# A change to a kernel

A Trainium2 kernel in raw Bass. Each change is traced through the code before it is run; then its result is given, and at the end why.

## The inputs

From the reference program:

~~~python
D_MODEL = 1024
BATCH = 1
SEQ = 256
DEPTH = 1
MIX_WIDTH = D_MODEL
MLA_WIDTH = MIX_WIDTH // 2
RET_WIDTH = MIX_WIDTH - MLA_WIDTH
MLA_HEADS = 4
MLA_NOPE_DIM = 128
MLA_ROPE_DIM = 64
MLA_QK_DIM = MLA_NOPE_DIM + MLA_ROPE_DIM
MLA_V_DIM = MLA_WIDTH // MLA_HEADS
MLA_Q_RANK = 256
MLA_KV_RANK = 128
Q_BLOCK = 128
RET_HEADS = 4
RET_HEAD_DIM = RET_WIDTH // RET_HEADS
RET_CHUNK = 128
MEM_TOKENS = 256
CROSS_HEADS = 4
CROSS_HEAD_DIM = D_MODEL // CROSS_HEADS
N_GROUPS = 4
EXPERTS_PER_GROUP = 8
N_EXPERTS = N_GROUPS * EXPERTS_PER_GROUP
TOP_K = 2
EXPERT_FF = 256
ROPE_BASE = 10000.0
EPS = 1e-6
NEG_INF = -1e30
IN_SPLITS = (MLA_Q_RANK, MLA_KV_RANK, MLA_ROPE_DIM, RET_WIDTH, RET_WIDTH, RET_WIDTH, RET_WIDTH)
IN_COLS = sum(IN_SPLITS)
D_RNN = D_MODEL
RG_HEADS = 4
RG_BLOCK = D_RNN // RG_HEADS
RG_C = 8.0
CONV4_WIDTH = 4
D_CONV = D_MODEL
CONV3_WIDTH = 3
D_FF = ((8 * D_MODEL + 3 * 256 - 1) // (3 * 256)) * 256
PLE_DIM = 256
W_IN = sum(IN_SPLITS_2)
def setup_inputs(seed=0):
    out = dict(first_inputs(seed))
    for name, value in second_inputs(seed + 1).items():
        if name != "x":
            out[name + "_2"] = value
    return out
def setup_inputs(seed=0):
    import zlib
    import numpy as np
    out = dict(_drawn_inputs(seed))
    spreads = {}
    factors = {'mla_q_norm_g': 7.698,
     'mla_kv_norm_g': 8.0,
     'mla_q_qk_g': 8.0,
     'mla_k_qk_g': 8.0,
     'ret_gn_g': 12.741,
     'cross_norm_g': 8.0,
     'mem_norm_g': 4.609,
     'cross_q_qk_g': 4.7,
     'cross_k_qk_g': 5.085,
     'b_rg_r_2': 200.0,
     'b_rg_i_2': 200.0,
     'g_ple_2': 200.0,
     'moe_norm_g': 8.0,
     'router_b_group': 8.0,
     'router_b_expert': 8.0,
     'g_mix_2': 8.0,
     'conv4_b_2': 64.0,
     'w_rg_r_2': 64.0,
     'w_rg_i_2': 38.0,
     'lru_lambda_2': 50.064,
     'g_ffn_2': 47.667,
     'p_2': 8.0,
     'conv4_w_2': 8.0,
     'w_ple_gate_2': 8.0,
     'w_ple_2': 8.0}
    for name, (base, spread) in spreads.items():
        noise = np.random.default_rng([zlib.crc32(name.encode()), seed]).standard_normal(out[name].shape)
        drawn = base * np.exp(spread * noise) if base else spread * noise
        out[name] = __import__('jax').numpy.asarray(drawn.astype(out[name].dtype))
    for name, factor in factors.items():
        out[name] = (out[name] * factor).astype(out[name].dtype)
    return out
~~~

## The kernel

This version passes the check below. Parts that the changes do not touch are left out, as marked.

~~~python
from contextlib import ExitStack
import numpy as np
import concourse.bass as bass
from concourse import mybir
F32 = mybir.dt.float32
F32R = mybir.dt.float32r
I32 = mybir.dt.int32
ALU = mybir.AluOpType
ACT = mybir.ActivationFunctionType
AX = mybir.AxisListType.X
P = 128
D = 1024
T = 2
KD = D // P
EPS = 1e-6
SLOT = 2048
RING = 3
# ... lines 18 to 20 left out
GROUPS, PER_GROUP = 4, 8
EXPERTS = GROUPS * PER_GROUP
FF = 256
D_FF = 2816
STEPS_FFN = D_FF // FF
STRIP = 32
QUAD = P // STRIP
QUADS = EXPERTS // QUAD
QUAD_UNITS = 3 * QUAD
# ... lines 30 to 35 left out
def constants():
    ident = np.eye(P, dtype=np.float32)
# ... lines 38 to 48 left out
    first = np.broadcast_to(np.arange(PER_GROUP, 0, -1), (P, PER_GROUP))
    earlier = np.triu(np.ones((P, P)), 1)
# ... lines 51 to 66 left out
def program(nc, a, out, ctx):
    def sb(name, shape, dt=F32):
        return ctx.enter_context(nc.sbuf_tensor(name, shape, dt))
    sems = {}
    def sem(name):
        if name not in sems:
            sems[name] = ctx.enter_context(nc.semaphore(name))
        return sems[name]
    bank = [ctx.enter_context(nc.psum_tensor(f"bank{b}", [P, 512], F32)) for b in range(8)]
# ... lines 76 to 79 left out
    stage = sb("stage", [P, RING, SLOT])
    split_memory, (w_hi, w_lo) = parts(("w_hi", [P, RING, SLOT], F32R), ("w_lo", [P, RING, SLOT], F32R))
# ... lines 82 to 84 left out
    zeros, ones, before_it = (sb(n, [P, P], F32R) for n in ("zeros", "ones", "before_it"))
    xs = sb("xs", [P, T, D])
# ... lines 87 to 94 left out
    slot_of = sb("slot_of", [P, T, P])
# ... lines 96 to 101 left out
    ident = const[:, 0:P]
# ... lines 103 to 107 left out
    earlier, place_numbers = const[:, at_tables:at_tables + P], const[:, at_tables + P:]
    slot_numbers = place_numbers[:, 0:P]
    norm_g = sb("norm_g", [P, 7, KD])
    ret_g = sb("ret_g", [P, HEADS])
    MEM_G, ATTN_G, CROSS_G, MOE_G, MIX_G, FFN_G, PLE_G, RET_G = range(8)
    def gain_of(gain, k):
        return ret_g[:, k - HEADS:k - HEADS + 1] if gain == RET_G else norm_g[:, gain, k:k + 1]
    gather_g = sb("gather_g", [P, KD])
# ... lines 116 to 146 left out
    hidden = sb("hidden", [P, T, FF])
# ... lines 148 to 159 left out
        at = taken[0]
# ... lines 161 to 190 left out
    c_scores = share1.rearrange("p (t h m) -> p t h m", t=T, h=HEADS)
# ... lines 192 to 197 stand in the diff
    xpad = rb("xpad", [P, 2, 259])
# ... lines 199 to 207 left out
    recurrent_memory.close()
# ... lines 209 to 215 stand in the diff
    chosen = eb("chosen", [P, T * EXPERTS], F32R)
    hot_rank = eb("hot_rank", [P, T, EXPERTS])
    counts = eb("counts", [P, EXPERTS])
    token_gates = eb("token_gates", [P, T, EXPERTS, 2])
    slot_gates = eb("slot_gates", [P, QUADS, 2])
    left_gates = eb("left_gates", [P, T, EXPERTS])
    x_sums, gate_scale = eb("x_sums", [P, T, 2]), eb("gate_scale", [P, T])
    over_n, over_i = eb("over_n", [P, 2]), eb("over_i", [P, 2], I32)
    eb("unused2", [P, 198])
# ... lines 225 to 231 stand in the diff
        return w.rearrange("(k p) n -> p k n", k=KD)[:, 4 * h:4 * h + 4, c0:c0 + n], 4 * n
    w_in, w_kv = a["w_in"][0], a["cross_w_kv"][0]
    before = []
# ... lines 235 to 246 left out
    U_OUT = len(before)
    U_CQ, U_CO = U_OUT + 4, U_OUT + 8
# ... lines 249 to 251 left out
    U_MOE = len(before)
    U_HEADS = U_MOE
    HEAD_GROUPS = (0, 1, 3, 4, None, 2, None, 5, 6)
    RX, GELU, C_CONV, X_CONV, RG_R, B_CONV, RG_I, G_R, G_C = range(9)
    UNITS_HEAD = len(HEAD_GROUPS)
    U_OUT2 = U_HEADS + UNITS_HEAD * HEADS
    U_FFN = U_OUT2 + 4
    FFN_BASE = U_FFN
    U_GATE = FFN_BASE + 3 * STEPS_FFN
    U_END = U_GATE + 4
# ... lines 262 to 276 left out
    class Stream:
# ... lines 278 to 287 left out
        def landings(self, u, per, i, pairs_only=False):
            n = 16 * self.uses(u, pairs_only)
            return i * (16 * self.uses(u + per, pairs_only) - n) + n if per and u + per < len(self.places) else n
        def last_in_slot(self, u):
            return max((v for v in range(u) if self.places[v] == self.places[u]), default=None)
    main = Stream([u % RING for u in range(U_END)], swiglu_pairs(FFN_BASE, STEPS_FFN))
    hi_ready, lo_ready, unit_done = main.hi_ready, main.lo_ready, main.unit_done
# ... lines 295 to 297 left out
    def load_unit(sp, src, cols, u0, st=main):
        slot_free(sp, st, u0)
        s = st.places[u0]
        dst = st.slot(u0)[:, 0:cols]
        if len(src.shape) == 3:
            dst = dst.rearrange("p (k n) -> p k n", k=src.shape[1])
        sp.dma_start(dst, src).then_inc(st.landed[s], 16)
    def load_both(sp, gate, up, u0, st=main):
# ... lines 306 to 308 left out
        for dst, src, landed in ((st.slot(u0)[:, 0:half], gate, st.landed), (st.slot(u0)[:, half:SLOT], up, st.up_landed)):
# ... lines 310 to 318 left out
    def chunk_of(v, c):
        return v.rearrange("p (k n) -> p k n", k=2)[:, :, 512 * c:512 * c + 512]
    def split_hi(act, cols, u0, per=0, i=0, st=main):
        s, src = u0 % RING, st.slot(u0)
        act.wait_ge(st.landed[st.places[u0]], st.landings(u0, per, i))
        if u0 >= RING:
            act.wait_ge(st.unit_done, count(u0 - RING + 1, per, i))
        if u0 in st.pairs:
            nc.scalar.activation(beside(w_hi, s, 0), of_both(st, u0, 0), ACT.Copy).then_inc(st.half_ready, 1)
            act.wait_ge(st.up_landed[st.places[u0]], st.landings(u0, per, i, pairs_only=True))
            nc.scalar.activation(beside(w_hi, s, 1), of_both(st, u0, 1), ACT.Copy).then_inc(st.hi_ready, 1)
            return
        half = cols // 2
        nc.scalar.activation(w_hi[:, s, 0:half], src[:, 0:half], ACT.Copy).then_inc(st.half_ready, 1)
        nc.scalar.activation(w_hi[:, s, half:cols], src[:, half:cols], ACT.Copy).then_inc(st.hi_ready, 1)
    def split_lo(dve, cols, u0, per=0, i=0, st=main):
        s, src = u0 % RING, st.slot(u0)
        half = cols // 2
        if u0 in st.pairs:
            dve.wait_ge(st.half_ready, count(u0 + 1, per, i))
            nc.vector.tensor_tensor(beside(w_lo, s, 0), of_both(st, u0, 0), beside(w_hi, s, 0).bitcast(F32), ALU.subtract)
            dve.wait_ge(st.hi_ready, count(u0 + 1, per, i))
            nc.vector.tensor_tensor(beside(w_lo, s, 1), of_both(st, u0, 1), beside(w_hi, s, 1).bitcast(F32),
                                    ALU.subtract).then_inc(st.lo_ready, 1)
            return
        dve.wait_ge(st.half_ready, count(u0 + 1, per, i))
        nc.vector.tensor_tensor(w_lo[:, s, 0:half], src[:, 0:half], w_hi[:, s, 0:half].bitcast(F32), ALU.subtract)
        dve.wait_ge(st.hi_ready, count(u0 + 1, per, i))
        nc.vector.tensor_tensor(w_lo[:, s, half:cols], src[:, half:cols], w_hi[:, s, half:cols].bitcast(F32),
                                ALU.subtract).then_inc(st.lo_ready, 1)
# ... lines 349 to 353 left out
        at = slice(half * n, half * n + half)
# ... lines 355 to 360 left out
        at = slice(half * n, half * n + half)
        dve.wait_ge(st.hi_ready if n else st.half_ready, u0 + 1)
        ins = nc.vector.tensor_tensor(w_lo[:, s, at], st.slot(u0)[:, at], w_hi[:, s, at].bitcast(F32), ALU.subtract)
# ... lines 364 to 369 left out
    quarter_signal = (sem("quarter_hi"), main.half_ready, sem("quarter_hi"), main.hi_ready)
    def quarter_hi(u0, q):
        at = quarter(u0, q)
        nc.scalar.activation(w_hi[at], stage[at], ACT.Copy).then_inc(quarter_signal[q], 1)
    def quarter_hi_ready(eng, u0, q):
        eng.wait_ge(quarter_signal[q], (2 * u0 + 1, u0 + 1, 2 * u0 + 2, u0 + 1)[q])
    def quarter_lo(dve, u0, q):
        at = quarter(u0, q)
        quarter_hi_ready(dve, u0, q)
        nc.vector.tensor_tensor(w_lo[at], stage[at], w_hi[at].bitcast(F32), ALU.subtract)\
# ... lines 380 to 387 stand in the diff
        return i % QUAD_UNITS // QUAD
# ... lines 389 to 396 stand in the diff
    def unit_read(eng, i):
        eng.wait_ge(sem(UNITS_DONE[kind_of(i)]), (2 if kind_of(i) == 2 else 1) * QUAD * (i // QUAD_UNITS + 1))
# ... lines 399 to 411 left out
    where, b = {}, 7
    for name in products:
        name, b = name if isinstance(name, tuple) else (name, 4 + (b + 1) % 4)
        where[name] = b, sum(at == b for at, _ in where.values())
# ... lines 416 to 422 left out
    def fills(ins, name):
        ins.then_inc(filled[where[name][0] - 4], 1)
    def product(eng, name):
        b, g = where[name]
        eng.wait_ge(filled[b - 4], g + 1)
        return bank[b]
    def frees(ins, name):
        ins.then_inc(freed[where[name][0] - 4], 1)
    def been_read(eng, name):
        b, g = where[name]
        eng.wait_ge(freed[b - 4], g + 1)
# ... lines 434 to 478 left out
    NORMS = ("mem", "attn", "crossq", "moe", "mix", "ffn", "ple", "final")
    ROW_SUMS = ("kc", "lat", "k", "q", "qc")
    ROW_ROOTS = ("kc", "lat", "k", "gn", "q", "qc")
    def nth(names, name):
        return names.index(name) + 1
# ... lines 484 to 488 left out
    def high_ready(eng, name, n):
        eng.wait_ge(sem("xT_hi"), 4 * TURNED.index(name) + nth(TURN_ORDER.get(name, range(4)), n))
    def at_k(name, k):
        return (k + 4) % KD if name in SHIFTED else k
    def copy_half(eng, name, j, dst, scale):
        b = product(eng, name)
        return nc.scalar.activation(dst, b[:, 256 * j:256 * j + 256], ACT.Copy, scale=scale)
# ... lines 496 to 501 stand in the diff
        eng.wait_ge(sem("over_known"), 1)
        return eng.value_load(over_i[0:1, 0:1], min_val=0, max_val=1)
    def routing(dve, then):
        tt, ts, stt = nc.vector.tensor_tensor, nc.vector.tensor_scalar, nc.vector.scalar_tensor_tensor
# ... lines 506 to 523 left out
        equal, hot1, weights, hot1_mine = (field(n) for n in range(4))
# ... lines 525 to 555 left out
        def differences():
# ... lines 557 to 559 left out
            tt(by_row(flat_of(diffs)), by_row(flat_of(logits)), across(best_logit), ALU.subtract).then_inc(sem("route_diffs"), 1)
        def number_slots():
            dve.wait_ge(sem("experts_chosen"), 1)
# ... lines 563 to 569 stand in the diff
                .then_inc(sem("slots_filled"), 1)
        def scale_gates():
            dve.wait_ge(sem("norm_half"), nth(NORMS, "moe"))
            then(tt(gate_scale[:], half_rstd[:], rstd[:], ALU.mult))
        def weigh():
# ... lines 575 to 586 left out
            then(tt(group_sum, group_sum, gate_scale[:], ALU.mult))
# ... lines 588 to 594 stand in the diff
        return choose, differences, number_slots, keep_counts, fill_slots, scale_gates, weigh, count_overflow
    END_FIRST, END_SECOND = slice(512, 768), slice(768, D)
    def store(eng, t, at):
        eng.dma_start(out[0].rearrange("(t p) d -> p t d", p=P)[:, t, at], embed[:, t, at]).then_inc(sem("stored"), 16)
    block = ctx.enter_context(nc.Block())
    @block.sync
    def _(sp):
        def memory(c):
            at = slice(512 * c, 512 * c + 512)
            sp.dma_start(xs[:, :, at], a["mem"][0].rearrange("(t p) d -> p t d", p=P)[:, :, at]).then_inc(sem(f"mem_loaded{c}"), 16)
        def first_unit(k, n, landed):
            sp.dma_start(stage[:, 0, 512 * k:512 * (k + n)].rearrange("p (k n) -> p k n", k=n), before[0][0][:, k:k + n])\
                .then_inc(landed, 16)
        def expert(w, k):
            return a[w][0].rearrange("e (p k) n -> e p (k n)", k=k)
# ... lines 610 to 616 stand in the diff
        first_unit(1, 1, main.up_landed[1])
        first_unit(2, 2, main.up_landed[0])
        load_unit(sp, *before[1], 1)
        load_unit(sp, *before[2], 2)
        sp.dma_start(x[:], a["x"][0].rearrange("(t p) d -> p t d", p=P)).then_inc(sem("x_loaded"), 16)
        for u in range(3, U_MOE):
            load_unit(sp, *before[u], u)
# ... lines 624 to 630 stand in the diff
                load_both(sp, *both_of(e, half), u0, st)
# ... lines 632 to 638 left out
            for i in range(steps - 1):
# ... lines 640 to 685 stand in the diff
        down2 = a["w_down_2"][0].rearrange("(c p k) n -> c p (k n)", k=2, p=P)
        swiglu_loads(lambda c, half: [gu2[:, 4 * half:4 * half + 4, w, bass.ds(c * FF, FF)] for w in range(2)],
                     lambda c: down2[bass.ds(c, 1)].rearrange("c p n -> p (c n)"), FFN_BASE, STEPS_FFN)
        for n, unit in enumerate(last):
            load_unit(sp, *unit, U_GATE + n)
        for n, (t, at) in enumerate(((0, slice(0, 512)), (0, slice(512, D)), (1, slice(0, 512)), (1, END_SECOND))):
# ... lines 692 to 696 left out
        nc.gpsimd.memset(one_col[:], 1.0).then_inc(sem("ones_set"), 1)
        pool.wait_ge(sem("x_loaded"), 16)
        for dst, src in small_loads:
# ... lines 700 to 704 left out
        ins.then_inc(sem("ones_set"), 1)
# ... lines 706 to 710 left out
    def _(act):
        for dst, src in first_loads:
# ... lines 713 to 723 left out
        def root(dst, src, inverse_ready, n=1):
# ... lines 725 to 731 left out
            nc.scalar.activation(junk[:, 0], src[:, 0], ACT.Square, accum_out=sums[:, 0:1]).then_inc(sem("norm_sums"), 1)
# ... lines 733 to 760 left out
        def copy_to(dst, name, rows=P, **kw):
# ... lines 762 to 767 left out
        act.wait_ge(sem("ones_set"), 1)
# ... lines 769 to 842 left out
        def wide_copy(c, u, dst, name=None):
# ... lines 844 to 869 left out
        def keys_values(w, dst, chunks=range(2)):
# ... lines 871 to 985 left out
        frees(copy_to(p_turned[:], "pT"), "pT")
        splits_to(U_CO + 4)
# ... lines 988 to 1000 stand in the diff
        act.wait_ge(sem("biased_ready"), 1)
# ... lines 1002 to 1007 stand in the diff
        def swiglu(name, base, steps, scale_of):
            def tanhs(e):
                act.wait_ge(unit_done, up_done(base, e))
                for t in range(T):
                    nc.scalar.activation(silu_t[:, t], columns_bank(e, t)[:, 0:FF], ACT.Tanh, scale=scale_of(t)).then_inc(sem(name + "_tanh"), 1)
            def high(e, to=aT_hi):
                act.wait_ge(sem(name + "_turned"), e + 1)
                nc.scalar.activation(flat3(to[:, 0:2]), bank[6][:, :], ACT.Copy).then_inc(sem(name + "_aT_hi"), 1)
# ... lines 1016 to 1030 left out
        def expert_quad(q):
# ... lines 1032 to 1038 left out
            nc.scalar.activation(hiddenT[:].rearrange("p k s -> p (k s)"), bank[7][:, 0:2 * P], ACT.Copy).then_inc(sem("hidden_copied"), 1)
            for c in range(2):
                act.wait_ge(sem("downs_done"), QUAD * (2 * q + c + 1))
                nc.scalar.activation(y_hi[:, c], bank[4 + c][:, :], ACT.Copy).then_inc(sem("expert_y_hi"), 1)
        def embed_copies(t):
            for c in range(2):
                act.wait_ge(sem("embed_filled"), 2 * t + c + 1)
                nc.scalar.activation(embed[:, t, 512 * c:512 * c + 512], bank[EMBED_BANKS[c]][:, :], ACT.Copy).then_inc(sem("embed_copied"), 1)
        for q in range(QUADS):
            if q == QUADS - 1:
                over_flag = overflow(act)
            expert_quad(q)
# ... lines 1051 to 1062 stand in the diff
                for t in range(T):
                    nc.scalar.activation(silu_t[:, t], bank[4 + t][:, 0:FF], ACT.Tanh, scale=half_rstd[:, t:t + 1]).then_inc(sem("over_tanh"), 1)
# ... lines 1065 to 1077 stand in the diff
        mix_squares(1, 1).then_inc(sem("norm_sums"), 1)
        warm_up(ACT.Sqrt)
        roots("mix")
        act.wait_ge(sem("ups_done"), QUAD * QUADS)
        split_hi(act, SLOT, U_HEADS + C_CONV)
        with act.Fori(0, HEADS) as h:
            def unit(j):
                split_hi(act, 512 if j in (RG_R, RG_I) else SLOT, U_HEADS + j, UNITS_HEAD, h)
            def done(j):
                act.wait_ge(unit_done, h * UNITS_HEAD + (U_HEADS + j + 1))
            def blocks(b):
# ... lines 1089 to 1152 left out
            nc.scalar.activation(ple_gate[:, t, at], x[:, t, at], ACT.Square, accum_out=total).then_inc(sem("norm_sums"), 1)
# ... lines 1154 to 1166 left out
        act.wait_ge(sem("norm_sums"), len(NORMS) + 3)
# ... lines 1168 to 1173 left out
        nc.scalar.activation(last, last, ACT.Copy, scale=inverse[:, 1:2]).then_inc(sem("result_half"), 1)
# ... lines 1175 to 1177 left out
    def _(dve):
# ... lines 1179 to 1181 left out
            ins.then_inc(sem("dve_chain"), 1)
            dve.wait_ge(sem("dve_chain"), chain[0])
# ... lines 1184 to 1188 left out
        tt, ts, stt = nc.vector.tensor_tensor, nc.vector.tensor_scalar, nc.vector.scalar_tensor_tensor
# ... lines 1190 to 1220 left out
        def rope(src, dst, lo, hi, ta, tb, heads=HEADS):
# ... lines 1222 to 1490 left out
            tt(dst, dst, pair(C_CO + 1)[t][:, :], ALU.add).then_inc(sem("x_cross"), 1)
            dve.wait_ge(sem("x_cross"), 2 + t)
# ... lines 1493 to 1502 left out
        tt(sums[:], x_sums[:, :, 0], x_sums[:, :, 1], ALU.add).then_inc(sem("norm_sums"), 1)
# ... lines 1504 to 1553 left out
        def expert_quad(q):
# ... lines 1555 to 1560 left out
            stt(hidden[:, 0], bank[6][:, FF:2 * FF], slot_gates[:, q, 0:1], silu_g[:, 0], ALU.mult, ALU.mult).then_inc(sem("expert_hidden"), 1)
            if q < QUADS - 1:
                gather_scaled(q + 1)
            for c in range(2):
                dve.wait_ge(sem("expert_y_hi"), 2 * q + c + 1)
                tt(y_lo[:, c], bank[4 + c][:, :], y_hi[:, c].bitcast(F32), ALU.subtract).then_inc(sem("expert_y_lo"), 1)
        def add_returned(returned, signal):
            for n in range(4):
                dve.wait_ge(sem(returned), n + 1)
                dst = x[:, n % 2, 512 * (n // 2):512 * (n // 2) + 512]
                tt(dst, dst, bank[n][:, :], ALU.add).then_inc(sem(signal), 1)
        for q in range(QUADS):
# ... lines 1573 to 1585 stand in the diff
                    dve.wait_ge(sem("over_tanh"), e * 2 + (t + 1))
                    stt(silu_g[:, t], silu_t[:, t], 1.0, bank[4 + t][:, 0:FF], ALU.add, ALU.mult).then_inc(sem("over_silu"), 1)
                for t in range(T):
                    dve.wait_ge(sem("over_silu"), e * 2 + (t + 1))
                    stt(hidden[:, t], bank[4 + t][:, FF:2 * FF], left_gates[:, t, bass.ds(e, 1)], silu_g[:, t], ALU.mult, ALU.mult)\
# ... lines 1591 to 1598 stand in the diff
        inverse_of(inverse[:], sums[:], D, "norm_sums", nth(NORMS, "mix"), "norm_inverse")
        dve.wait_ge(sem("norm_rstd"), nth(NORMS, "mix"))
        nc.vector.tensor_copy(row_wide, rstd[:].unsqueeze(2).to_broadcast([P, T, P])).then_inc(sem("row_wide"), 1)
# ... lines 1602 to 1607 left out
        ins = tt(scale_row2, scale_row, scale_row, ALU.mult)
# ... lines 1609 to 1724 left out
            dve.wait_ge(sem("norm_sums"), len(NORMS) + 1)
# ... lines 1726 to 1737 left out
        end_squares(0, right, result_sums[:, 0, 1:2]).then_inc(sem("norm_sums"), 1)
# ... lines 1739 to 1741 left out
        for at in (left, right):
# ... lines 1743 to 1746 left out
        dve.wait_ge(sem("norm_sums"), len(NORMS) + 2)
# ... lines 1748 to 1750 left out
        end_squares(1, END_SECOND, end_sums[:, 1:2]).then_inc(sem("norm_sums"), 1)
# ... lines 1752 to 1759 left out
    def _(pe):
        mm = nc.tensor.matmul
# ... lines 1762 to 1773 left out
        def transpose(o, src):
            return nc.tensor.transpose(o, src, ident)
# ... lines 1776 to 1849 left out
        def turn(name, src, waits, pairs=range(4)):
            for s, n in waits:
                pe.wait_ge(sem(s), n)
            view = src[:].rearrange("p t (k q) -> p t k q", k=KD)
            for n in pairs:
                b = to_fill(pe, f"{name}{n}")
                for j in range(2):
                    for t in range(T):
                        ins = transpose(b[:, 256 * j + P * t:256 * j + P * t + P], view[:, t, 2 * n + j])
                fills(ins, f"{name}{n}")
# ... lines 1860 to 1992 left out
        pe.wait_ge(sem("ones_set"), 2)
# ... lines 1994 to 2112 left out
        def last_columns(t, before={}):
# ... lines 2114 to 2124 left out
            pe.wait_ge(sem("x_cross"), 2 + t)
# ... lines 2126 to 2130 left out
        def route_tile(t, ks):
            if ks[0] == 0:
                to_fill(pe, f"router{t}")
            for k in ks:
                ins = mm(bank[where[f"router{t}"][0]][:, 0:CHOICES], raw_turned[:, k, P * t:P * t + P], r_w[:, k],
                         start=k == 0, stop=k == KD - 1)
            if ks[-1] == KD - 1:
                fills(ins, f"router{t}")
        early, late = range(0, KD // 2), range(KD // 2, KD)
        pe.wait_ge(lo_ready, U_CO + 4)
# ... lines 2141 to 2143 left out
        def first_products():
            been_read(pe, "moe0")
            been_read(pe, "moe1")
            for t in range(T):
                route_tile(t, early)
        last_columns(1, before={1: lambda: turn_tile(0), 3: first_products}).then_inc(unit_done, 1)
        def waiting(n):
# ... lines 2151 to 2175 stand in the diff
            units = [QUAD_UNITS * q + QUAD * kind + j for j in range(QUAD)]
            units_here(pe, q, kind)
            for k in range(KD):
                if kind == 0 and k % 4 == 0:
                    pe.wait_ge(sem("rows_ready"), 2 * q + k // 4 + 1)
                for j, i in enumerate(units):
                    ins = mm(bank[6][strip(j), FF * kind:FF * kind + FF], xg[:, k, strip(j)], expert_unit(i)[:, FF * k:FF * k + FF],
                             start=k == 0, stop=k == KD - 1)
                    if k == KD - 1:
                        ins.then_inc(sem(UNITS_DONE[kind]), 1)
# ... lines 2186 to 2192 stand in the diff
            for t in range(T):
                ins = transpose(bank[7][:, 2 * P + P * t:2 * P + P * t + P], slot_of[:, t])
# ... lines 2195 to 2201 left out
        def down(q):
            units = [QUAD_UNITS * q + QUAD * 2 + j for j in range(QUAD)]
            units_here(pe, q, 2)
# ... lines 2205 to 2210 stand in the diff
                        ins = mm(bank[4 + c][strip(j), :], hiddenT[:, k, strip(j)], expert_unit(i)[:, at:at + 512], start=k == 0, stop=k == 1)
                        if k == 1:
                            ins.then_inc(sem("downs_done"), 1)
        def bring_back(q):
            pe.wait_ge(sem("token_now"), q + 1)
            for c in range(2):
# ... lines 2217 to 2220 left out
                for t in range(T):
# ... lines 2222 to 2227 stand in the diff
            else:
                pe.wait_ge(sem("ple_loaded"), 16)
                been_read(pe, "pT")
# ... lines 2231 to 2236 left out
        for q in range(QUADS):
# ... lines 2238 to 2243 left out
            if q == QUADS - 1:
                pe.wait_ge(sem("embed_copied"), 4)
# ... lines 2246 to 2256 stand in the diff
            ins.then_inc(sem("over_started"), 1)
# ... lines 2258 to 2264 stand in the diff
                ins.then_inc(sem("over_columns"), 1)
                pe.wait_ge(sem("over_hidden"), e * 2 + 2)
                view = hidden[:].rearrange("p t (q k) -> p t k q", k=2)
# ... lines 2268 to 2270 left out
                ins.then_inc(sem("over_turned"), 1)
# ... lines 2272 to 2282 left out
        def swiglu(name, base, steps):
# ... lines 2284 to 2341 left out
            step(1, first=True)
            with pe.Fori(2, steps - 1) as i:
# ... lines 2344 to 2351 stand in the diff
            for t in range(T):
                ins = transpose(b[:, P * t:P * t + P], row_wide[:, t])
# ... lines 2354 to 2364 stand in the diff
                            turn_scales()
# ... lines 2366 to 2403 left out
        head(0, first=True)
# ... lines 2405 to 2413 left out
        def gate_tile(o, t, c, half, first=0):
# ... lines 2415 to 2454 left out
~~~

## The check

Each version is built for the chip and then run in the instruction-level simulator with its race detector on. The run must end, and the outputs must be finite and agree with the reference within bounds. A version can fail by a data race, a semaphore race, a deadlock, NaN or inf, wrong values, a read of memory that it has not written, or a refusal by the build. The simulator fills memory that was never written with NaN and refuses most reads of bytes that still belong to an earlier tile. The race detector takes semaphore waits and drains, with what follows from them, as order. Queue order serves between TensorE's matmuls and transposes, except in the row-tile case below; on another engine it does not order a compute instruction's write after an earlier compute instruction's read, whatever the distance. It also counts as data races, when nothing orders them, two engines on one PSUM bank and 32-partition quadrant, reads included; two matmuls from different row tiles of one tiling mode into one bank and quadrant; and two Pool instructions in which different Q7 cores both read or both write the same 16 partitions, the cores being counted from each operand's start partition. A wait on an engine's compute instruction covers its earlier compute instructions. Most reads of SBUF or PSUM bytes last written under another tensor's name are refused, padding included.

## Change 1, to the kernel above

~~~diff
--- before.py
+++ after.py
@@ -192,6 +192,7 @@
     c_probsT = share2.rearrange("p (t h m) -> p t h m", t=T, h=HEADS)
     qk_r = [xs[:, :, 256 * w:256 * w + 256].rearrange("p t (h d) -> p t h d", h=HEADS) for w in (0, 1)]
     attention_memory.close()
+    embed = sb("embed", [P, T, D])
     recurrent_memory = ExitStack()
     def rb(name, shape, dt=F32):
         return recurrent_memory.enter_context(nc.sbuf_tensor(name, shape, dt))
@@ -209,7 +210,7 @@
     expert_memory = ExitStack()
     def eb(name, shape, dt=F32):
         return expert_memory.enter_context(nc.sbuf_tensor(name, shape, dt))
-    over_keys, over_values, over_scores = (eb(n, [P, SLOT])[:] for n in ("over_keys", "over_values", "over_scores"))
+    over_values, over_scores = (eb(n, [P, SLOT])[:] for n in ("over_values", "over_scores"))
     raw_turned = eb("raw_turned", [P, KD, T * P])
     over_latent = [eb(f"over_latent{n}", [P, SLOT])[:] for n in range(2)]
     logits, biased, diffs, exps = (eb(n, [P, T, FIELDS * PER_GROUP]) for n in ("logits", "biased", "diffs", "exps"))
@@ -225,7 +226,10 @@
     over_queries, over_turned = (eb(n, [P, SLOT])[:] for n in ("over_queries", "over_turned"))
     over_hT = over_queries.rearrange("p (a k n) -> p a k n", a=4, k=2)[:, 0]
     expert_memory.close()
-    embed, p_in = xs, hidden
+    p_in = hidden
+    kept = xs[:].rearrange("p t (k q) -> p t k q", k=KD)
+    def by_part(c, t):
+        return kept[:, t, :, 64 * c:64 * c + 64].rearrange("p k q -> p q k")
     ple_gate = sb("ple_gate", [P, T, D])
     fin_g = sb("fin_g", [P, D])
     def columns(w, c0, n, h):
@@ -380,8 +384,10 @@
             .then_inc(main.lo_ready if q == 3 else sem("first_lo"), 1)
     HI, LO = [whole[:, s] for s in range(RING)], [whole[:, RING + s] for s in range(RING)]
     ROWS_UNIT = 7
-    places = [HI[0], LO[0], HI[1], LO[1], over_latent[0], over_latent[1], over_turned, over_keys, over_queries, over_scores,
-              xs[:].rearrange("p t n -> p (t n)"), stage[:, 2], stage[:, 0], stage[:, 1], over_values, HI[2], LO[2]]
+    def whole_of(v):
+        return v[:].rearrange("p t n -> p (t n)")
+    places = [over_latent[0], over_latent[1], over_turned, over_queries, over_scores, whole_of(embed), over_values,
+              stage[:, 2], stage[:, 0], stage[:, 1], whole_of(x), HI[2], LO[2], HI[0], LO[0], HI[1], LO[1], whole_of(raw_turned)]
     LAPS = len(places)
     units_landed = [[sem(f"{kind}_landed{n}") for n in range(2)] for kind in ("gates", "ups", "downs")]
     def kind_of(i):
@@ -389,8 +395,8 @@
     def expert_unit(i):
         return rows_unit[:] if i == ROWS_UNIT else places[(i - (i > ROWS_UNIT)) % LAPS]
     def before_in_place(i):
-        n = i - LAPS
-        return n - 1 if n <= ROWS_UNIT else n
+        n = i - (i > ROWS_UNIT) - LAPS
+        return n + (n >= ROWS_UNIT)
     def units_here(eng, q, kind):
         eng.wait_ge(units_landed[kind][q % 2], 16 * QUAD * (q // 2 + 1))
     UNITS_DONE = ("gates_done", "ups_done", "downs_done")
@@ -496,6 +502,8 @@
     def up_done(base, e):
         return base + 2 if isinstance(e, int) and e == 0 else e * 3 + (base + 1)
     EMBED_BANKS = (4, 5)
+    def of_columns(v, f):
+        return v.rearrange("p (k n) -> p k n", k=KD)[:, :, P * f:P * f + P]
     def by_slots(v):
         return v.rearrange("p t (e s) -> p t e s", e=QUAD)
     def overflow(eng):
@@ -563,7 +571,8 @@
             b = product(dve, "rank")
             then(stt(flat_of(hot_rank), b[:, 0:T * EXPERTS], 1.0, chosen[:].bitcast(F32), ALU.add, ALU.mult))
         def keep_counts():
-            frees(nc.vector.tensor_copy(counts[:], bank[where["rank"][0]][:, T * EXPERTS:(T + 1) * EXPERTS]), "rank")
+            dve.wait_ge(sem("experts_counted"), 1)
+            nc.vector.tensor_copy(counts[:], bank[where["rank"][0]][:, T * EXPERTS:(T + 1) * EXPERTS]).then_inc(sem("counts_kept"), 1)
         def fill_slots(q):
             tt(by_slots(slot_of[:]), slot_numbers[:, 1:STRIP + 1].unsqueeze(1).unsqueeze(1).to_broadcast([P, T, QUAD, STRIP]),
                hot_rank[:, :, QUAD * q:QUAD * q + QUAD].unsqueeze(3).to_broadcast([P, T, QUAD, STRIP]), ALU.is_equal)\
@@ -588,7 +597,7 @@
             nc.vector.tensor_copy(token_gates[:, :, :, 1], half_rstd[:].unsqueeze(2).to_broadcast([P, T, EXPERTS])).then_inc(sem("token_gates"), 1)
             tt(token_gates[:, :, :, 0], chosen_exps, by_token(group_sum).to_broadcast([P, T, EXPERTS]), ALU.mult).then_inc(sem("token_gates"), 1)
         def count_overflow():
-            been_read(dve, "rank")
+            dve.wait_ge(sem("counts_kept"), 1)
             then(ts(counts[:], counts[:], STRIP + 0.5, None, ALU.is_gt))
             then(nc.vector.tensor_reduce(over_n[:, 0:1], counts[:], AX, ALU.max))
             nc.vector.tensor_copy(over_i[:, 0:1], over_n[:, 0:1]).then_inc(sem("over_known"), 1)
@@ -610,7 +619,13 @@
         experts_w = expert("expert_w_gate", KD), expert("expert_w_up", KD), expert("expert_w_down", 2)
         def load_expert(sp, i):
             q, kind = i // QUAD_UNITS, kind_of(i)
-            sp.dma_start(expert_unit(i), experts_w[kind][QUAD * q + i % QUAD]).then_inc(units_landed[kind][q % 2], 16)
+            src = experts_w[kind][QUAD * q + i % QUAD]
+            sp.dma_start(expert_unit(i), src).then_inc(units_landed[kind][q % 2], 16)
+        def load_last_downs(c, landed):
+            for i in range(QUADS * QUAD_UNITS - QUAD, QUADS * QUAD_UNITS):
+                unit_read(sp, before_in_place(i))
+                src = experts_w[2][i % QUAD + EXPERTS - QUAD]
+                sp.dma_start(chunk_of(expert_unit(i), c), chunk_of(src, c)).then_inc(landed, 16)
         memory(0)
         first_unit(0, 1, main.landed[0])
         memory(1)
@@ -624,7 +639,7 @@
             if u == U_CO:
                 sp.wait_ge(sem("x_attn"), 1)
                 sp.dma_start(ple_w[:], a["w_ple_2"][0].rearrange("(p k) n -> p (k n)", k=2)).then_inc(sem("ple_loaded"), 16)
-                for i in (4, 5, 6):
+                for i in (0, 1, 2):
                     load_expert(sp, i)
         def swiglu_loads(both_of, down_of, base, steps, st=main):
             def both(e, half, u0):
@@ -640,46 +655,53 @@
                 step(i)
             load_unit(sp, down_of(steps - 1), 2048, base + 3 * steps - 1, st=st)
         sp.wait_ge(lo_ready, U_CO + 2)
-        load_expert(sp, 12)
+        load_expert(sp, 8)
         sp.wait_ge(sem("cross_scored"), 4)
-        load_expert(sp, 8)
-        load_expert(sp, 9)
+        load_expert(sp, 3)
+        load_expert(sp, 5)
         been_read(sp, "cp11")
-        load_expert(sp, 10)
-        product(sp, "catc1")
-        load_expert(sp, 11)
+        load_expert(sp, 4)
         product(sp, "catc3")
-        load_expert(sp, 15)
-        for u, units in ((U_CO + 2, (13,)), (U_CO + 3, (14,))):
+        load_expert(sp, 6)
+        for u, i in ((U_CO + 2, 9), (U_CO + 3, 10)):
             sp.wait_ge(lo_ready, u + 1)
-            for i in units:
-                load_expert(sp, i)
-        for u, units in ((U_CO + 1, (16, 17)), (U_CO + 2, (0, 1)), (U_CO + 3, (2, 3, ROWS_UNIT))):
+            load_expert(sp, i)
+        for u, units in ((U_CO + 1, (12, 13)), (U_CO + 2, (14, 15)), (U_CO + 3, (ROWS_UNIT, 16, 17))):
             sp.wait_ge(unit_done, u + 1)
             for i in units:
                 load_expert(sp, i)
-        for i in range(LAPS + 1, QUADS * QUAD_UNITS):
+        for t in range(T):
+            product(sp, f"router{t}")
+        load_expert(sp, 18)
+        sp.wait_ge(sem("norm_sums"), nth(NORMS, "moe"))
+        sp.wait_ge(sem("x_kept"), 4)
+        load_expert(sp, 11)
+        for i in range(LAPS + 1, QUADS * QUAD_UNITS - QUAD):
             unit_read(sp, before_in_place(i))
             load_expert(sp, i)
+        load_last_downs(0, units_landed[2][1])
+        load_last_downs(1, sem("last_halves"))
+        w_in2 = a["w_in_2"][0].rearrange("(k p) n -> p k n", k=KD)
+        rg = [a[w][0].rearrange("h (k p) n -> h p k n", k=2) for w in ("w_rg_r_2", "w_rg_i_2")]
+        def load_head(h, j):
+            u, group = U_HEADS + UNITS_HEAD * h + j, HEAD_GROUPS[j]
+            if group is None:
+                load_unit(sp, rg[j != RG_R][h:h + 1].rearrange("h p k n -> p (h k) n"), 512, u)
+            else:
+                load_unit(sp, w_in2[:, :, bass.ds(h * 256 + group * D, 256)], 2048, u)
+        sp.wait_ge(sem("downs_done"), 2 * QUAD * (QUADS - 1))
+        for j in range(RING):
+            load_head(0, j)
         with sp.If(overflow(sp) > 0):
             sp.wait_ge(sem("over_started"), 1)
-            blocks = [a[w][0].rearrange("e (k p) n -> e p k n", k=KD) for w in ("expert_w_gate", "expert_w_up")]
             with sp.Fori(0, EXPERTS) as e:
                 sp.wait_ge(sem("over_started"), e + 1)
-                for dst, src in zip((over_keys, over_values), blocks):
-                    sp.dma_start(dst[:].rearrange("p (k n) -> p k n", k=KD), src[bass.ds(e, 1)].rearrange("e p k n -> p (e k) n"))\
-                        .then_inc(sem("over_landed"), 16)
-                sp.dma_start(over_scores[:], experts_w[2][bass.ds(e, 1)].rearrange("e p n -> p (e n)")).then_inc(sem("over_landed"), 16)
-        sp.wait_ge(sem("downs_done"), 2 * QUAD * (QUADS - 1))
-        w_in2 = a["w_in_2"][0].rearrange("(k p) n -> p k n", k=KD)
-        rg = [a[w][0].rearrange("h (k p) n -> h p k n", k=2) for w in ("w_rg_r_2", "w_rg_i_2")]
+                for dst, src in zip((over_latent[0], over_latent[1], over_scores), experts_w):
+                    sp.dma_start(dst, src[bass.ds(e, 1)].rearrange("e p n -> p (e n)")).then_inc(sem("over_landed"), 16)
         for h in range(HEADS):
-            for j, group in enumerate(HEAD_GROUPS):
-                u = U_HEADS + UNITS_HEAD * h + j
-                if group is None:
-                    load_unit(sp, rg[j != RG_R][h:h + 1].rearrange("h p k n -> p (h k) n"), 512, u)
-                else:
-                    load_unit(sp, w_in2[:, :, bass.ds(h * 256 + group * D, 256)], 2048, u)
+            for j in range(UNITS_HEAD):
+                if h or j >= RING:
+                    load_head(h, j)
         for n, unit in enumerate(middle):
             load_unit(sp, *unit, U_OUT2 + n)
         gu2 = a["w_gate_up_2"][0].rearrange("(k p) (w n) -> p k w n", k=KD, w=2)
@@ -988,13 +1010,18 @@
         warm_up(ACT.Sqrt)
         def turned_high(n, to, cols):
             return nc.scalar.activation(to, product(act, f"moe{n}")[:, 0:cols].rearrange("p (k q) -> p k q", k=to.shape[1]), ACT.Copy)
+        def keep(c, t):
+            nc.scalar.activation(by_part(c, t), x[:, t, 512 * c:512 * c + 512].rearrange("p (q k) -> p q k", k=KD), ACT.Copy).then_inc(sem("x_kept"), 1)
         act.wait_ge(sem("x_cross"), 1)
+        keep(0, 0)
         for n in range(2):
             frees(turned_high(n, raw_turned[:, 2 * n:2 * n + 2], 512), f"moe{n}")
+        frees(turned_high(2, raw_turned[:, KD // 2:, 0:P], 512), "moe2")
         for t in range(T):
             ins = nc.scalar.activation((silu_t, silu_g)[t][:].rearrange("p t f -> p (t f)"), x[:, t, 0:512], ACT.Square, accum_out=x_sums[:, t, 0:1])
         ins.then_inc(sem("first_squares"), 1)
-        frees(turned_high(2, raw_turned[:, KD // 2:, 0:P], 512), "moe2")
+        keep(0, 1)
+        keep(1, 0)
         for n in (3, 4):
             frees(turned_high(n, raw_turned[:, 2 * n - 2:2 * n, P:2 * P], 256), f"moe{n}")
         roots("moe")
@@ -1002,6 +1029,8 @@
         for t in range(T):
             frees(nc.scalar.activation(logits[:, t, 0:CHOICES], product(act, f"router{t}")[:, 0:CHOICES], ACT.Copy, scale=rstd[:, t:t + 1]),
                   f"router{t}")
+        act.wait_ge(sem("x_cross"), 3)
+        keep(1, 1)
         warm_up(ACT.Exp)
         act.wait_ge(sem("route_diffs"), 1)
         nc.scalar.activation(exps[:], diffs[:], ACT.Exp).then_inc(sem("route_exps"), 1)
@@ -1051,12 +1080,16 @@
             if q == QUADS - 2:
                 for t in range(T):
                     embed_copies(t)
-        def first_head_splits():
-            act.wait_ge(sem("gates_done"), QUAD * QUADS)
-            for u in (U_HEADS, U_HEADS + 1):
-                split_hi(act, SLOT, u)
-        with act.If(over_flag < 1):
-            first_head_splits()
+        def first_columns_hi(f):
+            u, s = U_HEADS, U_HEADS % RING
+            if f == 0:
+                act.wait_ge(main.landed[s], main.landings(u, 0, 0))
+                act.wait_ge(sem("gates_done"), QUAD * QUADS)
+            nc.scalar.activation(of_columns(w_hi[:, s], f), of_columns(stage[:, s], f), ACT.Copy).then_inc(hi_ready if f else main.half_ready, 1)
+        first_columns_hi(0)
+        for c in range(2):
+            act.wait_ge(sem("expert_returned"), 2 * c + 1)
+            nc.scalar.activation(x[:, 0, 512 * c:512 * c + 512], bank[2 * c][:, :], ACT.Copy).then_inc(sem("x_moe0"), 1)
         with act.If(over_flag > 0):
             with act.Fori(0, EXPERTS) as e:
                 act.wait_ge(sem("over_columns"), e + 1)
@@ -1065,13 +1098,14 @@
                 act.wait_ge(sem("over_turned"), e + 1)
                 nc.scalar.activation(over_hT.rearrange("p k n -> p (k n)"), bank[6][:, :], ACT.Copy).then_inc(sem("over_copied"), 1)
             act.wait_ge(sem("x_over"), 4)
-            first_head_splits()
         def mix_squares(c, t):
             at = slice(512 * c, 512 * c + 512)
-            act.wait_ge(sem("x_moe"), 2 * c + t + 1)
+            act.wait_ge(sem("x_moe1" if t else "x_moe0"), c + 1)
             unread = (y_tanh, gr_tanh, gc_tanh, states)[2 * c + t]
             return nc.scalar.activation(unread[:], x[:, t, at], ACT.Square, accum_out=result_sums[:, t, c:c + 1])
         high_parts("mix", MIX_G)
+        first_columns_hi(1)
+        split_hi(act, SLOT, U_HEADS + 1)
         mix_squares(0, 0)
         mix_squares(0, 1)
         mix_squares(1, 0)
@@ -1573,13 +1607,25 @@
             if q == QUADS - 1:
                 over_flag = overflow(dve)
             expert_quad(q)
-        add_returned("expert_returned", "x_moe")
-        with dve.If(over_flag < 1):
-            split_lo(dve, SLOT, U_HEADS)
+        def first_columns_lo(f):
+            s = U_HEADS % RING
+            dve.wait_ge(hi_ready if f else main.half_ready, U_HEADS + 1)
+            tt(of_columns(w_lo[:, s], f), of_columns(stage[:, s], f), of_columns(w_hi[:, s], f).bitcast(F32), ALU.subtract)\
+                .then_inc(lo_ready if f else sem("first_columns"), 1)
+        def copy_sum(c):
+            dve.wait_ge(sem("expert_returned"), 2 * c + 2)
+            nc.vector.tensor_copy(x[:, 1, 512 * c:512 * c + 512], bank[2 * c + 1][:, :]).then_inc(sem("x_moe1"), 1)
+        copy_sum(0)
+        first_columns_lo(0)
+        copy_sum(1)
         with dve.If(over_flag > 0):
-            dve.wait_ge(sem("x_moe"), 4)
+            for name in ("x_moe0", "x_moe1"):
+                dve.wait_ge(sem(name), 2)
             stt(left_gates[:], hot_rank[:], STRIP + 0.5, token_gates[:, :, :, 0], ALU.is_gt, ALU.mult)
-            tt(raw_turned[:], raw_turned[:], norm_g[:, MOE_G].unsqueeze(2).to_broadcast([P, KD, T * P]), ALU.mult).then_inc(sem("over_rows"), 1)
+            dve.wait_ge(sem("over_blocks"), KD)
+            for k in range(KD):
+                ins = ts(raw_turned[:, k], bank[4 + k // 2][:, 256 * (k % 2):256 * (k % 2) + 256], gather_g[:, k:k + 1], None, ALU.mult)
+            ins.then_inc(sem("over_rows"), 1)
             dve.wait_ge(sem("over_rows"), 1)
             with dve.Fori(0, EXPERTS) as e:
                 for t in range(T):
@@ -1591,8 +1637,8 @@
                         .then_inc(sem("over_hidden"), 1)
             add_returned("over_returned", "x_over")
             dve.wait_ge(sem("x_over"), 4)
-            split_lo(dve, SLOT, U_HEADS)
         low_parts("mix", MIX_G)
+        first_columns_lo(1)
         split_lo(dve, SLOT, U_HEADS + 1)
         dve.wait_ge(sem("norm_sums"), nth(NORMS, "mix"))
         then(tt(sums[:], result_sums[:, :, 0], result_sums[:, :, 1], ALU.add))
@@ -2151,25 +2197,26 @@
             for _ in range(n):
                 mm(bank[3][:, 0:P], zeros[:], ones[:], start=True, stop=True)
         been_read(pe, "moe2")
+        route_tile(0, late)
         turn_tile(1)
-        route_tile(0, late)
         been_read(pe, "moe3")
         been_read(pe, "moe4")
         route_tile(1, late)
-        waiting(16)
+        waiting(24)
         pe.wait_ge(sem("experts_chosen"), 1)
         b = to_fill(pe, "rank")
         mm(b[:, 0:T * EXPERTS], before_it[:], chosen[:], start=True, stop=False)
-        mm(b[:, EXPERTS:T * EXPERTS], ones[:], chosen[:, 0:EXPERTS], start=False, stop=True)
+        fills(mm(b[:, EXPERTS:T * EXPERTS], ones[:], chosen[:, 0:EXPERTS], start=False, stop=True), "rank")
         for t in range(T):
             ins = mm(b[:, T * EXPERTS:(T + 1) * EXPERTS], ones[:], chosen[:, EXPERTS * t:EXPERTS * t + EXPERTS], start=t == 0, stop=t == T - 1)
-        fills(ins, "rank")
-        x_blocks = x[:].rearrange("p t (q k) -> p t k q", k=KD)
+        ins.then_inc(sem("experts_counted"), 1)
         def gather(q):
+            if q == 0:
+                pe.wait_ge(sem("x_kept"), 4)
             pe.wait_ge(sem("slots_filled"), q + 1)
             for k in range(KD):
                 for t in range(T):
-                    ins = mm(bank[4 + k // 4][:, P * (k % 4):P * (k % 4) + P], x_blocks[:, t, k], slot_of[:, t], start=t == 0, stop=t == T - 1)
+                    ins = mm(bank[4 + k // 4][:, P * (k % 4):P * (k % 4) + P], kept[:, t, k], slot_of[:, t], start=t == 0, stop=t == T - 1)
                 if k % 4 == 3:
                     ins.then_inc(sem("expert_gathered"), 1)
         def columns(q, kind):
@@ -2186,7 +2233,7 @@
         def turn_slots(q):
             if q == 0:
                 pe.wait_ge(sem("token_gates"), 2)
-                been_read(pe, "rank")
+                pe.wait_ge(sem("counts_kept"), 1)
             for j in range(QUAD):
                 for t in range(T):
                     mm(bank[7][strip(j), 0:2], slot_of[:, t, strip(j)], token_gates[:, t, QUAD * q + j], start=t == 0, stop=t == T - 1)
@@ -2205,6 +2252,8 @@
             pe.wait_ge(sem("hidden_copied"), q + 1)
             pe.wait_ge(sem("rows_ready"), 2 * min(q + 2, QUADS))
             for c in range(2):
+                if q == QUADS - 1 and c:
+                    pe.wait_ge(sem("last_halves"), 16 * QUAD)
                 for k in range(2):
                     at = D * k + 512 * c
                     for j, i in enumerate(units):
@@ -2222,6 +2271,10 @@
                     ins = mm(bank[2 * c + t][:, :], token_now[:, t], y_lo[:, c], start=False, stop=q == QUADS - 1)
                     if q == QUADS - 1:
                         ins.then_inc(sem("expert_returned"), 1)
+        def add_tokens():
+            for c in range(2):
+                for t in range(T):
+                    mm(bank[2 * c + t][:, :], ident, by_part(c, t), start=False, stop=False)
         def embed_products(t):
             if t:
                 pe.wait_ge(sem("embed_copied"), 2)
@@ -2246,11 +2299,18 @@
                 over_flag = overflow(pe)
             down(q)
             bring_back(q)
+            if q == QUADS - 3:
+                add_tokens()
             if q == QUADS - 2:
                 for t in range(T):
                     embed_products(t)
         def overflow_experts():
-            pe.wait_ge(sem("x_moe"), 4)
+            for name in ("x_moe0", "x_moe1"):
+                pe.wait_ge(sem(name), 2)
+            for k in range(KD):
+                for t in range(T):
+                    ins = transpose(bank[4 + k // 2][:, 256 * (k % 2) + P * t:256 * (k % 2) + P * t + P], kept[:, t, k])
+                ins.then_inc(sem("over_blocks"), 1)
             pe.wait_ge(sem("over_rows"), 1)
             for n in range(4):
                 ins = mm(bank[n][:, :], zeros[:], y_hi[:, 0], start=True, stop=False)
@@ -2258,7 +2318,7 @@
             with pe.Fori(0, EXPERTS) as e:
                 pe.wait_ge(sem("over_landed"), e * 48 + 48)
                 for t in range(T):
-                    for at, weights in ((0, over_keys), (FF, over_values)):
+                    for at, weights in ((0, over_latent[0]), (FF, over_latent[1])):
                         for k in range(KD):
                             ins = mm(bank[4 + t][:, at:at + FF], raw_turned[:, k, P * t:P * t + P], weights[:, FF * k:FF * k + FF],
                                      start=k == 0, stop=k == KD - 1)
@@ -2344,8 +2404,8 @@
                 step(i)
             step(steps - 1, final=True)
             down(steps - 1, base + 3 * steps - 1, 0, 0, last_step=True)
-        turn("mix", x, [("x_moe", 2)], (0, 1))
-        turn("mix", x, [("x_moe", 4)], (2, 3))
+        turn("mix", x, [("x_moe0", 1), ("x_moe1", 1)], (0, 1))
+        turn("mix", x, [("x_moe0", 2), ("x_moe1", 2)], (2, 3))
         def turn_scales():
             pe.wait_ge(sem("row_wide"), 1)
             b = to_fill(pe, "scales")
@@ -2354,11 +2414,14 @@
             fills(ins, "scales")
         def head(h, first=False):
             def features(j, b):
-                pe.wait_ge(lo_ready, h * UNITS_HEAD + (U_HEADS + j + 1))
+                if not (first and j == RX):
+                    pe.wait_ge(lo_ready, h * UNITS_HEAD + (U_HEADS + j + 1))
                 s = (U_HEADS + j) % RING
                 for f in range(2):
                     if first and j == RX and f == 0:
+                        pe.wait_ge(sem("first_columns"), 1)
                         highs_first(s, b)
+                        pe.wait_ge(lo_ready, U_HEADS + 1)
                         continue
                     for k in range(KD):
                         if first and j == GELU and f == 0 and k == 6:
~~~

### Trace

1. Hunks in order.
 - `embed` becomes its own [P, T, D] tensor after `attention_memory.close()`; `over_keys` goes. `kept`/`by_part` are views of `xs`.
 - `places` is reordered to 18 entries, with embed, x and raw_turned in and xs and over_keys out; `before_in_place` is rewritten.
 - `of_columns` is added.
 - `keep_counts` and `count_overflow` use `experts_counted` and `counts_kept` in place of frees/been_read of "rank".
 - SP: new load order, last downs in halves (`last_halves`), three head loads before the overflow block, overflow weights in over_latent and over_scores.
 - ACT: `keep` (sem x_kept), `first_columns_hi`, token sums of t=0 copied from banks 0 and 2 (x_moe0).
 - DVE: `first_columns_lo`, `copy_sum` (x_moe1), overflow rows rebuilt from banks 4 to 7.
 - PE: `fills` of "rank" moved up, gather from `kept`, `add_tokens` in banks 0 to 3, `over_blocks`, mix turns on x_moe0/x_moe1.

2. Places. `expert_unit(i)` uses `places[(i - (i > 7)) % 18]`. Unit 8 goes to place 7 (stage 2), 11 to place 10 (x), 18 to place 17 (raw_turned), 19 to place 0. `before_in_place(19)`: 19 - 1 - 18 = 0, giving 0. For 25: 6, giving 6. For 26: n = 7, giving 8, and unit 8 is at place 7, as is 26 (25 % 18). For 92: 73, giving 74, both at place 1. The formula is right.

3. Are units 0 to 18 each loaded once before `range(LAPS + 1, ...)`, that is from 19? The calls give 0,1,2; 8; 3,5; 4; 6; 9,10; 12 to 17 with 7; 18; 11. All nineteen are there.

4. Do the moved loads keep their address waits? embed takes the base of the freed region, where over_keys stood. Old unit 8 (over_keys) followed `cross_scored`; new unit 5 (embed) does too. over_queries (3) also follows cross_scored, over_scores (4) follows cp11 and over_values (6) follows catc3, each as its buffer did before. Stage units 8, 9, 10 follow lo_ready of U_CO+1, +2, +3, and the HI/LO units follow the same unit_done waits. x (unit 11) waits `norm_sums` for "moe" and `x_kept` 4, and raw_turned (18) waits both router products. Readers of x unseen in the left-out lines are not guessed at.

5. Last downs: units 92 to 95, sources `i % 4 + 28` = 28 to 31, places 1 to 4. First halves raise `units_landed[2][1]` to 16·4·4 = 256, which `units_here(pe, 7, 2)` expects; second halves raise last_halves to 64, which `pe.wait_ge(sem("last_halves"), 16 * QUAD)` awaits before c = 1. `chunk_of` takes columns 512c of each 1024, matching `at = D * k + 512 * c`. Consistent.

6. Head loads wait downs_done 2·4·7 = 56, quads 0 to 6. The last stage users are units 80 to 82, downs of quad 6, so they are covered. HI2, LO2, HI0, LO0 last hold units 84 to 87, gates of quad 7, covered by `gates_done` 32. HI1 and LO1 hold 88 and 89, ups of quad 7, covered by `ups_done` before `C_CONV`. The slot of U_HEADS follows from the U_CO+1 to HI2 pairing as 2, if the four U_CO units end `before`.

7. First head unit: `first_columns_hi(0)` raises half_ready and `(1)` raises hi_ready, each once for U_HEADS; DVE's two waits use U_HEADS + 1; PE waits first_columns, then lo_ready. high_parts needs only the PE turns, which precede head 0. No cycle appears there. The body of `highs_first` is left out.

8. Now the "rank" bank. PE issues
 `fills(mm(b[:, EXPERTS:T * EXPERTS], ones[:], chosen[:, 0:EXPERTS], start=False, stop=True), "rank")`
 and directly afterwards, for t = 0 and 1,
 `ins = mm(b[:, T * EXPERTS:(T + 1) * EXPERTS], ones[:], ...)`, then `ins.then_inc(sem("experts_counted"), 1)`.
 The bank is one and the same b, columns 64 to 95 over all 128 partitions, so all four quadrants are written.

9. Who reads b meanwhile? `number_slots` does `b = product(dve, "rank")`, which is `eng.wait_ge(filled[b - 4], g + 1)`, and then `then(stt(flat_of(hot_rank), b[:, 0:T * EXPERTS], ...))`. That wait is met when the second matmul completes. Before the change `fills(ins, "rank")` sat on the last count matmul, so the wait covered all writes to the bank. Now two TensorE writes follow the increment.

10. Does anything else order them? `experts_chosen`, the other DVE wait, precedes all the rank matmuls. `experts_counted` is waited on only in `keep_counts`, a separate function whose read of the counts is indeed covered; number_slots does not wait on it. PE has no wait between the filling matmul and the count matmuls. So VectorE reads columns 0 to 63 while TensorE may write columns 64 to 95 of the same bank and quadrants. Disjoint columns do not help: the Trainium skill's PSUM page makes the conflict one per bank and 32-partition quadrant, whatever the columns, and says that colliding reads return wrong data. This suspicion stays open to the end.

11. Is "rank" still freed? The only printed `frees(..., "rank")` was in keep_counts, and it now increments counts_kept. freed of that bank therefore stays one short. The old been_read in `turn_slots` guarded bank 7, so rank sits there; under plain rotation mix0 to mix3 would take 4, 5, 6, 7. The product list and `to_fill` are left out, but if to_fill waits for the earlier product's free, PE stops at the next product in bank 7, and a later been_read there would be short too. That is a likely hang, well after step 8.

12. add_tokens: `mm(bank[2 * c + t][:, :], ident, by_part(c, t), start=False, stop=False)` after quad 5 adds x into open groups. Kept column 128k + 64c + q holds x column 512c + 8q + k; by_part's "p q k" order gives 8q + k again, so the values match. `copy_sum` and ACT's copy can then write x directly; x's last unit (83, downs of quad 6) is done by expert_returned.

13. Gather: `kept[:, t, k]` is 128 wide; q = 0..63 from c = 0, then 64..127 from c = 1, equal to the old `(q k)` block of x. PE waits x_kept 4. Correct.

14. Overflow rows: PE fills two blocks per bank in 4 to 7 and DVE waits `over_blocks` KD = 8 before reading. That order holds.

15. Weighing: step 10 needs only the normal path, early in the expert phase, and no wait closes it on any schedule. Step 11 would come later and rests partly on left-out lines. The forecast is a data race on the rank bank between the count matmuls and DVE's hot_rank read, met first.

Verdict before the run: it fails with a data race (chance of passing: 4 in 100).

### Result

The version failed with a data race.

~~~text
PsumBankConflict: PSUM bank conflict (core 0): DVE READ(bank7) and the earlier PE WRITE(bank7) both use PSUM bank 7, partitions 0-31, and nothing orders them: the earlier instruction is PE instruction #1090 and engine DVE is only synchronized with PE instructions through #1088.
Prior Instruction I-4273 :  PE Matmult out=[dt.float32@bank7_set+64:[[512, 128], [1, 32]]] in=[dt.float32r@chosen_set+32:[[64, 128], [1, 32]], dt.float32r@ones_set:[[128, 128], [1, 128]]] start_tensor_calc=False stop_tensor_calc=True tile_size=(128, 128) tile_position=(0, 0)  update:S[experts_counted]++1
Current Instruction I-2129 : DVE TensorScalarPtr wait:S[bank7_filled]>=17 out=[dt.float32@hot_rank_set:[[64, 128], [1, 64]]] in=[dt.float32@bank7_set:[[512, 128], [1, 64]], 1, dt.float32@chosen_set:[[64, 128], [1, 64]]] op0=AluOpType.add reverse0=False op1=AluOpType.mult reverse1=False apply_transpose=False is_tensor_scalar_addr=False is_scalar_tensor_tensor=True is_tensor_tensor_scan=False negate_second_output=False  update:S[dve_chain]++1
~~~

## Trying a fix

Steps 8 to 10 found it: DVE's hot_rank read of bank 7 waits only for bank7_filled 17, PE #1088, while count matmul #1090 follows. PE must wait until that read frees "rank" before counting; this keeps the early read and restores step 11's missing free.

~~~diff
--- before.py
+++ after.py
@@ -570,5 +570,6 @@
             dve.wait_ge(sem("experts_chosen"), 1)
             b = product(dve, "rank")
-            then(stt(flat_of(hot_rank), b[:, 0:T * EXPERTS], 1.0, chosen[:].bitcast(F32), ALU.add, ALU.mult))
+            frees(stt(flat_of(hot_rank), b[:, 0:T * EXPERTS], 1.0, chosen[:].bitcast(F32), ALU.add, ALU.mult), "rank")
+            been_read(dve, "rank")
         def keep_counts():
             dve.wait_ge(sem("experts_counted"), 1)
@@ -2208,4 +2209,5 @@
         mm(b[:, 0:T * EXPERTS], before_it[:], chosen[:], start=True, stop=False)
         fills(mm(b[:, EXPERTS:T * EXPERTS], ones[:], chosen[:, 0:EXPERTS], start=False, stop=True), "rank")
+        been_read(pe, "rank")
         for t in range(T):
             ins = mm(b[:, T * EXPERTS:(T + 1) * EXPERTS], ones[:], chosen[:, EXPERTS * t:EXPERTS * t + EXPERTS], start=t == 0, stop=t == T - 1)
~~~

The DVE read completes before either count matmul starts, and counts_kept still protects the count read from turn_slots. One free per rank product is restored, and DVE's own wait replaces the chain wait. A deadlock would need keep_counts called before number_slots, which is unlikely. The larger risk is a hidden fault in the many reordered loads or in left-out readers of x, xs or x_moe. Chance of passing: 77 in 100.

The patched version failed with a data race.

~~~text
RaceCondition: Single-core race (core 0)
WRITE(hT_hi) without proper synchronization with prior op READ(over_i) which is SP_sequencer instruction #150, but this WRITE is only synchronized with SP_sequencer instructions through #147.
Prior Instruction I-323 :  SP TensorLoad wait:S[over_known]>=1 out=[R[SP_tmp_load_over_i_322]] in=[dt.int32@over_i_set:[[2, 1], [1, 1]]] 
Current Instruction I-1193 : ACT Activation wait:S[bank4_filled]>=18 out=[dt.float32r@hT_hi_set:[[2048, 128], [1, 256]]] in=[dt.float32@bank4_set:[[512, 128], [1, 256]], 0, dt.float32@norm_g_set+32:[[56, 128], [1, 1]], 0] func=ActivationFunctionType.Copy 
~~~

### A second try, on top of the first

The rank-bank race is gone from the report, and a second fault that it hid now shows. SP instruction #150 reads over_i, and ACT's hT_hi write, which waits for bank4_filled 18, likely reuses those bytes; ACT is synchronized with SP only through #147. Before change 1, overflow(sp) came ahead of every head load, so ACT's wait for main.landed of the first head unit covered the read. The change put the load_head(0, j) loop ahead of `with sp.If(overflow(sp) > 0):`. The flag read has to precede the loads again, while the loads stay ahead of the overflow block. Taking it after the downs_done wait and before the loop does both; an extra semaphore is not needed. The ACT, DVE and PE flags are already read before the last down products.

~~~diff
--- before.py
+++ after.py
@@ -692,7 +692,8 @@
                 load_unit(sp, w_in2[:, :, bass.ds(h * 256 + group * D, 256)], 2048, u)
         sp.wait_ge(sem("downs_done"), 2 * QUAD * (QUADS - 1))
+        over_flag = overflow(sp)
         for j in range(RING):
             load_head(0, j)
-        with sp.If(overflow(sp) > 0):
+        with sp.If(over_flag > 0):
             sp.wait_ge(sem("over_started"), 1)
             with sp.Fori(0, EXPERTS) as e:
~~~

The first head load is now issued after SP's read, and first_columns_hi(0) waits for its landing before high_parts writes hT_hi, so the read is ordered. SP waits for over_known with all expert loads already issued, so no cycle should arise, and the flag is kept across loads as ACT keeps its own. A further hidden fault is possible in the head phase, whose buffers and waits are largely left out. Chance of passing: 80 in 100.

The patched version passed the check.

The run confirms both patches together; neither was passed alone, and nothing was run on a chip. They cure both faults. The first gives up the overlap of the count matmuls with DVE's `hot_rank` read; counts in a PSUM bank free at that point would keep it. The second puts SP's flag read ahead of the first head loads; a semaphore from SP after its read, awaited by ACT, would not. That `hT_hi` reuses `over_i`'s bytes rests on left-out lines and the message.

## Why change 1 failed

The rule that decides the first fault, in the Trainium skill's PSUM page and the check alike, is one engine at a time per bank and 32-partition quadrant, disjoint columns included. Before the change the increment sat on the last count matmul, so one wait covered every write to the bank.

The second fault has another rule. Loading a flag into a register is a read of SBUF by that engine's sequencer. Another engine may write those bytes again only once its waits, direct or through other engines, cover that read. A wait for the landing of a DMA that SP issues after the read covers it; a wait for the landing of one issued before it does not.

The Trainium skill measures a TensorE write against a VectorE read of one bank and quadrant as `PSUM_COLLISION` with wrong read data. A run on the chip would meet that whenever the two overlap in time; whether they do here was not run.

The trace in hindsight. The forecast was right. Steps 8 to 10 decided it and hold.

Step 11's missing free of "rank" is real in the printed code: `keep_counts` no longer calls `frees`. Its "likely hang" rests on the left-out product list and `to_fill`, and was not run. The patched version does not have it: the free now comes with the `hot_rank` read. Step 7's word on `high_parts` also rests on a left-out body, and step 6's slot on `before`.

The trace missed a second fault. Steps 1 and 6 note the head loads moved ahead of the overflow block and check the buffers that they fill, but not what their landing had ordered: SP's read of `over_i` before ACT's write of `hT_hi`. It showed once the first conflict was gone.

To carry over. When a completion increment is moved to an earlier matmul so that a reader can start sooner, check whether later matmuls still write the same PSUM bank and quadrants, even in other columns. Check too that a replaced free signal still reaches the counter it used to raise. When a load is moved ahead of another instruction of its engine, such as a flag read, check whether a wait on that load's landing was what ordered a later write after that instruction.
